# A change to a kernel

A Trainium2 kernel in Tile. Each change is traced through the code before it is run; then its result is given, and at the end why.

## The inputs

From the reference program:

~~~python
D_MODEL = 1024
BATCH = 1
SEQ = 256
DEPTH = 2
HEAD_DIM = 64
Q_BLOCK = 128
MIX_W = 256
N_BRANCH = 4
SB_HEADS = 4
NSA_HEADS = 4
NSA_GATES = 3
CMP_LEN = 32
CMP_STRIDE = 16
SEL_LEN = 64
SEL_TOPK = 16
WINDOW = 512
RET_HEADS = 4
RET_CHUNK = 128
GLA_HEADS = 4
GLA_DK = 32
GLA_DV = 64
GLA_LOWRANK = 16
GLA_TAU = 16.0
GLA_CHUNK = 64
PEER_HEADS = 8
N_KEYS = 128
N_EXPERTS = N_KEYS * N_KEYS
PEER_TOPK = 16
PEER_QDIM = 256
PEER_BLOCK = 128
DN_ALPHA = (2 * DEPTH) ** 0.25
DN_BETA = (8 * DEPTH) ** -0.25
LN_EPS = 1e-5
NEG = -1e30
IN_WIDTHS = (
    MIX_W, MIX_W, MIX_W,
    NSA_HEADS * HEAD_DIM,
    HEAD_DIM, HEAD_DIM, HEAD_DIM, HEAD_DIM, HEAD_DIM, HEAD_DIM,
    NSA_HEADS * NSA_GATES,
    MIX_W, MIX_W, MIX_W, MIX_W,
    GLA_HEADS * GLA_DK, GLA_HEADS * GLA_DK,
    GLA_HEADS * GLA_DV, GLA_HEADS * GLA_DV,
    GLA_LOWRANK,
    N_BRANCH * D_MODEL,
)
IN_TOTAL = sum(IN_WIDTHS)
kernel_name = 'hybrid_sb_nsa_ret_gla_peer_deepnorm'
def setup_inputs(seed: int = 0) -> dict:
    key = jax.random.key(seed)
    ks = jax.random.split(key, 24)
    f32 = jnp.float32
    L = DEPTH
    def nrm(k, shape, scale):
        return jax.random.normal(k, shape, f32) * scale
    return {
        'x': nrm(ks[0], (BATCH, SEQ, D_MODEL), 1.0),
        'ln_in_g': 1.0 + nrm(ks[1], (D_MODEL,), 0.02),
        'ln_in_b': nrm(ks[2], (D_MODEL,), 0.02),
        'w_in': nrm(ks[3], (L, D_MODEL, IN_TOTAL), D_MODEL ** -0.5),
        'nsa_cmp_pos': nrm(ks[4], (L, CMP_LEN, HEAD_DIM), 0.1),
        'nsa_cmp_wk': nrm(ks[5], (L, CMP_LEN * HEAD_DIM, HEAD_DIM), (CMP_LEN * HEAD_DIM) ** -0.5),
        'nsa_cmp_wv': nrm(ks[6], (L, CMP_LEN * HEAD_DIM, HEAD_DIM), (CMP_LEN * HEAD_DIM) ** -0.5),
        'ret_gn_g': 1.0 + nrm(ks[7], (L, MIX_W), 0.02),
        'ret_gn_b': nrm(ks[8], (L, MIX_W), 0.02),
        'gla_w_alpha': nrm(ks[9], (L, GLA_LOWRANK, GLA_HEADS * GLA_DK), GLA_LOWRANK ** -0.5),
        'gla_b_alpha': nrm(ks[10], (L, GLA_HEADS * GLA_DK), 0.1),
        'gla_norm_g': 1.0 + nrm(ks[11], (L, GLA_HEADS * GLA_DV), 0.02),
        'w_branch': nrm(ks[12], (L, N_BRANCH, MIX_W, D_MODEL), DN_BETA * MIX_W ** -0.5),
        'w_out': nrm(ks[13], (L, D_MODEL, D_MODEL), DN_BETA * D_MODEL ** -0.5),
        'ln1_g': 1.0 + nrm(ks[14], (L, D_MODEL), 0.02),
        'ln1_b': nrm(ks[15], (L, D_MODEL), 0.02),
        'peer_wq': nrm(ks[16], (L, D_MODEL, PEER_HEADS * PEER_QDIM), D_MODEL ** -0.5),
        'peer_keys': nrm(ks[17], (L, PEER_HEADS, 2, N_KEYS, PEER_QDIM // 2), (PEER_QDIM // 2) ** -0.5),
        'peer_u': nrm(ks[18], (L, N_EXPERTS, D_MODEL), D_MODEL ** -0.5),
        'peer_v': nrm(ks[19], (L, N_EXPERTS, D_MODEL), DN_BETA * PEER_HEADS ** -0.5),
        'ln2_g': 1.0 + nrm(ks[20], (L, D_MODEL), 0.02),
        'ln2_b': nrm(ks[21], (L, D_MODEL), 0.02),
    }
def setup_inputs(seed=0):
    import zlib
    import numpy as np
    out = dict(_drawn_inputs(seed))
    spreads = {}
    factors = {'nsa_cmp_pos': 5.289,
     'ret_gn_g': 25.381,
     'ret_gn_b': 25.373,
     'gla_w_alpha': 4.853,
     'gla_b_alpha': 8.0,
     'gla_norm_g': 24.595,
     'nsa_cmp_wk': 3.246}
    for name, (base, spread) in spreads.items():
        noise = np.random.default_rng([zlib.crc32(name.encode()), seed]).standard_normal(out[name].shape)
        drawn = base * np.exp(spread * noise) if base else spread * noise
        out[name] = jnp.asarray(drawn.astype(out[name].dtype))
    for name, factor in factors.items():
        out[name] = (out[name] * factor).astype(out[name].dtype)
    return out
~~~

## The kernel

This version passes the check below. Parts that the changes do not touch are left out, as marked.

~~~python
import math
from contextlib import ExitStack, nullcontext
import numpy as np
import concourse.bass as bass
import concourse.tile as tile
from concourse import mybir
from concourse._compat import with_exitstack
F32 = mybir.dt.float32
F32R = mybir.dt.float32r
F16 = mybir.dt.float16
I32 = mybir.dt.int32
U32 = mybir.dt.uint32
# ... lines 13 to 15 left out
PSUM = bass.MemoryType.PSUM
P = 128
S = 256
D = 1024
ND = D // P
# ... lines 21 to 24 left out
NB = 128
RUNS = [16, 8, 5, 4, 3, 2, 2, 2] + [1] * 8
NCAND = sum(RUNS)
# ... lines 28 to 43 left out
def make_consts():
# ... lines 45 to 49 left out
    s_, t_ = i[:, None], i[None, :]
# ... lines 51 to 72 left out
    for h in range(4):
        sl = 2.0 ** (-8.0 * (h + 1) / 4)
        for tb in range(2):
# ... lines 76 to 95 left out
def lay_out(x, ln_in_g, ln_in_b, w_in, nsa_cmp_pos, nsa_cmp_wk, nsa_cmp_wv, ret_gn_g, ret_gn_b,
            gla_w_alpha, gla_b_alpha, gla_norm_g, w_branch, w_out, ln1_g, ln1_b,
            peer_wq, peer_keys, peer_u, peer_v, ln2_g, ln2_b):
    A = lambda v: np.ascontiguousarray(np.asarray(v))
    w_in = A(w_in)
    L = w_in.shape[0]
# ... lines 102 to 109 left out
    wt = w_in[:, :, cols].reshape(L, ND, P, N_T + 32, P).transpose(0, 3, 2, 1, 4)
    c1 = r(512, 256) + r(1932, 256)
    c2 = r(2700, 256) + r(1216, 64) + r(1344, 64) + r(1408, 12) + r(3212, 16)
    wn1 = w_in[:, :, c1].reshape(L, 4, 2, P, 512).transpose(0, 1, 3, 2, 4)
    wn2 = w_in[:, :, c2].reshape(L, 4, 2, P, 412).transpose(0, 1, 3, 2, 4)
    pos = A(nsa_cmp_pos).reshape(L, 16, 2, 64).transpose(0, 2, 3, 1).reshape(L, P, 16)
    wk = A(nsa_cmp_wk).reshape(L, 16, P, 64).transpose(0, 2, 1, 3)
# ... lines 117 to 123 stand in the diff
    consts, masks, small = make_consts()
    d = dict(
# ... lines 126 to 132 stand in the diff
@with_exitstack
def trunk(ctx: ExitStack, tc: tile.TileContext, a: dict, out: bass.AP):
    nc = tc.nc
    L = a["wt"].shape[0]
    mm = nc.tensor.matmul
    act = nc.scalar.activation
    tt = nc.vector.tensor_tensor
    ts = nc.vector.tensor_scalar
    stt = nc.vector.scalar_tensor_tensor
    root = ctx.enter_context(tc.tile_pool(name="root", bufs=1))
    stream = ctx.enter_context(tc.tile_pool(name="stream", bufs=3))
# ... lines 144 to 149 stand in the diff
    identr = small[:, 0:128]
    iota = small[:, 128:256]
    onec = root.tile([P, 1], F32, name="onec")
    nc.vector.memset(onec, 1.0)
# ... lines 154 to 156 left out
    xh = root.tile([P, ND, S], F32R, name="xh")
    xl = root.tile([P, ND, S], F32R, name="xl")
    def bank(name):
        return psr.tile([P, 512], F32, tag="rot", name=name)
    def abank(name):
        return psa.tile([P, 512], F32, tag="att", name=name)
    def two(name):
        return psb[0].tile([P, 2, 512], F32, tag="two", name=name)
    def split(raw, hi, lo, pool=False):
        act(hi, raw, AF.Copy)
        if pool:
            nc.gpsimd.tensor_tensor(lo, raw, hi.bitcast(F32), op=ALU.subtract)
        else:
            last_lo[0] = tt(lo, raw, hi.bitcast(F32), op=ALU.subtract)
    last_lo, last_mm, ln_end = [None], [None], [None]
    def unit(src, shape=(P, D), pool=False, where=None):
        raw = stream.tile(list(shape), F32, tag="raw", name="raw")
        nc.sync.dma_start(raw, src)
        hi = (where or stream).tile(list(shape), F32R, tag="hi", name="hi")
# ... lines 176 to 181 stand in the diff
        return mm(o, al, bh, start=False, stop=stop)
    def tblock(src, o, pool=False, fresh=False):
        hi, lo = unit(src, (P, ND, P), pool)
        if fresh:
            for n, (w, x_) in enumerate(((hi, xh), (lo, xh), (hi, xl))):
                for k in range(ND):
                    last_mm[0] = mm(o, w[:, k, :], x_[:, k, :], start=n == 0 and k == 0, stop=n == 2 and k == ND - 1)
            return
        for k in range(ND):
            last_mm[0] = three(o, hi[:, k, :], lo[:, k, :], xh[:, k, :], xl[:, k, :], k == 0, k == ND - 1)
# ... lines 192 to 196 left out
    def layer_norm(get, g_src, b_src, pool, last=None):
        g = pool.tile([P, D], F32, tag="lng", name="lng", bufs=1)
        b = pool.tile([P, D], F32, tag="lnb", name="lnb", bufs=1)
        for t_, s_ in ((g, g_src), (b, b_src)):
            nc.sync.dma_start(t_, bass.AP(tensor=s_.tensor, offset=s_.offset, ap=[[0, P], [1, D]]))
        def block(tb):
            st = tiny.tile([P, 2, 6], F32, tag="lnst", name="lnst")
# ... lines 204 to 210 left out
            for k in range(2):
# ... lines 212 to 218 left out
                pt = abank("pt")
# ... lines 220 to 233 left out
    def natural(y, parts, first, last, tbs=(0, 1)):
        for tb, half in ((0, None), (1, 0), (1, 1)):
            if tb not in tbs:
                continue
            sl = slice(tb * P, (tb + 1) * P)
            for n, (ah, al, hi, lo) in enumerate(parts):
                for h in ((0, 1) if half is None else (half,)):
                    hs = slice(h * 512, h * 512 + 512)
                    o = y[tb][h]
                    mm(o, ah[:, sl], hi[:, hs], start=first and n == 0, stop=False)
                    mm(o, ah[:, sl], lo[:, hs], start=False, stop=False)
                    mm(o, al[:, sl], hi[:, hs], start=False, stop=last and n == len(parts) - 1)
# ... lines 246 to 255 stand in the diff
            tmp = eb.enter_context(tc.tile_pool(name=f"tmp{l}", bufs=1, reuse_waits="tile"))
            last_exp = [None]
            tc.keep_in_program_order(nc.scalar.preload_act_table_set("natural_log_exp_and_others"))
            def proj_pair(b0, n, dst, scale=1.0, func=AF.Copy):
                o = bank("o_t")
                for j in range(n):
                    tblock(a["wt"][l, b0 + j], o[:, j * S:(j + 1) * S])
                act(dst, o[:, :n * S].rearrange("p (j t) -> p j t", j=n) if n > 1 else o[:, :S], func, scale=scale)
            def new(name, n=2):
# ... lines 265 to 287 stand in the diff
                    act(sg, raw, AF.Sigmoid)
                nc.gpsimd.tensor_tensor(raw, raw, sg, op=ALU.mult)
            def proj(b0, n, nm, scale=1.0):
                t_ = new(nm, n)
                proj_pair(b0, n, t_, scale)
# ... lines 293 to 333 stand in the diff
                obv = ob.rearrange("p (j t) -> p j t", j=2)
                for hb in range(2):
                    z = two("z")
                    for par in range(2):
                        rows = slice(64 * par, 64 * par + 64)
                        mm(z[:, par, 0:256], sbk[rows, hb, 0:128], sbq[rows, hb, :], start=True, stop=True)
                        mm(z[:, par, 256:384], sbk[rows, hb, 128:256], sbq[rows, hb, 128:256], start=False, stop=True, skip_group_check=True)
                    zv = z[:, :, 0:384]
                    e = tmp.tile([P, 2, 384], F32, tag="sbe", name="sbe")
# ... lines 343 to 345 left out
                    sp = tmp.tile([P, 2, 384], F32, tag="sbsp", name="sbsp")
# ... lines 347 to 359 left out
                    for par in range(2):
                        rows = slice(64 * par, 64 * par + 64)
# ... lines 362 to 366 left out
            def nsa():
                blk = []
                for src, nm in ((kc0, "bk"), (vc0, "bv")):
                    b_ = at.tile([P, 16, 15], F32, name=nm)
                    sv = src.rearrange("p (b i j) -> p b i j", b=16, i=8)
                    for j in range(2):
                        rows = slice(64 * j, 64 * j + 64)
# ... lines 374 to 384 left out
                cv = abank("cv")
# ... lines 386 to 399 left out
                for tb in range(2):
                    for h in range(4):
                        base, hb = (h % 2) * 64, h // 2
                        rows = slice(base, base + 64)
# ... lines 404 to 422 left out
                pt = abank("cpt")
# ... lines 424 to 432 left out
                for br, kT in enumerate((ks, kw)):
                    pT = tmp.tile([P, 2, 4, S], F32, tag="w8", name="npT")
                    for tb in range(2):
                        w_ = (tb + 1) * P
                        sc = tmp.tile([P, 4, w_], F32, tag=f"w{2 * tb + 2}", name="nsc")
                        bk = two("nse")
                        bv_ = bk.rearrange("p r (j s) -> p r j s", j=2)
                        for par in range(2):
                            rows = slice(par * 64, par * 64 + 64)
# ... lines 442 to 463 left out
            def finish(n, og, sil_t, gi, bi):
                pt = abank("fpt")
# ... lines 466 to 477 left out
            def retention():
                dc = C("ret").rearrange("p (h t) -> p h t", h=4)
                o = abank("ro")
                ov = o.rearrange("p (b h d) -> p b h d", b=2, h=4)
                for hb in range(2):
                    z = two("rz")
                    for par in range(2):
                        rows = slice(64 * par, 64 * par + 64)
# ... lines 486 to 500 left out
                st = tiny.tile([P, 8, 6], F32, tag="rst", name="rst")
# ... lines 502 to 506 left out
                tt(ogv, ogv, mv[:, :, 0:1].to_broadcast([P, 8, 64]), op=ALU.subtract)
                tt(ogv, ogv, rs[:, :, None].to_broadcast([P, 8, 64]), op=ALU.mult)
                return lambda: finish(2, og.rearrange("p b h d -> p b (h d)"), silr, 0, 1)
            def gla():
                x0 = abank("ga")
                for tb in range(2):
                    sl = slice(tb * P, (tb + 1) * P)
                    mm(x0[:, sl], lrT[:, sl], wal, start=True, stop=False)
                    mm(x0[:, sl], C("ones")[:1, :], bal, start=False, stop=True)
                e = tmp.tile([P, S], F32, tag="gae", name="gae")
                act(e, x0[:, :S], AF.Abs)
                act(e, e, AF.Exp, scale=-1.0)
                act(e, e, AF.Ln, bias=onec)
# ... lines 520 to 526 stand in the diff
                    fa, fb = abank("gfa"), abank("gfb")
                    mm(fa, ls[:, tb, :], T[:, 0:4, :].rearrange("p j t -> p (j t)"), start=True, stop=True)
                    mm(fb[:, 0:384], ls[:, tb, :], T[:, 4:7, :].rearrange("p j t -> p (j t)"), start=True, stop=True)
# ... lines 530 to 541 stand in the diff
                    return ap.rearrange("p (g u r) -> p g u r", u=2, r=1 << j)[:, :, 1, :]
                def level(big, c0, tb, hs, j):
                    m = 1 << j
                    for hi_, h in enumerate(hs):
                        rows = slice(32 * h, 32 * h + 32)
                        mm(big[:, hi_, c0:c0 + 64].rearrange("p (g r) -> p g r", r=m), kf[tb][rows, j, :], upper(qf[tb][rows, j, :], j),
# ... lines 548 to 553 left out
                for hp in range(2):
                    hs = (2 * hp, 2 * hp + 1)
                    for tb in range(2):
                        sl = slice(tb * P, (tb + 1) * P)
                        big = two("big")
                        for hi_, h in enumerate(hs):
                            rows = slice(32 * h, 32 * h + 32)
# ... lines 561 to 569 left out
                    for hi_, h in enumerate(hs):
                        rows = slice(32 * h, 32 * h + 32)
# ... lines 572 to 575 left out
                o = abank("go")
                ov = o.rearrange("p (b h d) -> p b h d", b=2, h=4)
                for h in range(4):
                    vv = lambda sb: v2[:, sb, h * 64:(h + 1) * 64]
                    mm(ov[:, 0, h, :], atts[0][:, h, :], vv(0), start=True, stop=True)
                    mm(ov[:, 1, h, :], atts[1][:, h, :], vv(1), start=True, stop=False)
                    mm(ov[:, 1, h, :], atto[:, h, :], vv(0), start=False, stop=True)
                sq = tmp.tile([P, 8, 64], F32, tag="w2", name="gsq")
                act(sq, o.rearrange("p (g d) -> p g d", g=8), AF.Square)
                ms = tiny.tile([P, 8], F32, tag="gms", name="gms")
                nc.vector.tensor_reduce(ms, sq, axis=AX.X, op=ALU.add)
                ts(ms, ms, 1.0 / 64, None, op0=ALU.mult)
                rs = rsqrt_eps(ms, [P, 8], "gn")
                og = tmp.tile([P, 2, 4, 64], F32, tag="og", name="og2")
# ... lines 590 to 596 stand in the diff
            def load_consts(k):
                o = COFF[GROUPS[k][0]][0]
                w = sum(COFF[n][1] for n in GROUPS[k])
                t_ = at.tile([P, w], F32, name="cs" + k)
                nc.sync.dma_start(t_, a["consts"][:, o:o + w])
                for n in GROUPS[k]:
                    cst[n] = t_[:, COFF[n][0] - o:COFF[n][0] - o + COFF[n][1]]
            C = lambda n: cst[n]
            ident = identr
            load_consts("a")
            wal = at.tile([16, P], F32, name="wal")
            nc.sync.dma_start(wal, a["walpha"][l])
            bal = at.tile([1, P], F32, name="bal")
# ... lines 610 to 612 left out
            chan = at.tile([P, 3, 2], F32, name="chan")
            nc.sync.dma_start(chan, a["chan"][l])
            lrT = at.tile([16, S], F32, name="lrT")
            pl = abank("pl")
            for tb in range(2):
                nc.tensor.transpose(pl[:16, tb * P:(tb + 1) * P], v2[:, tb, 396:412], identr)
            act(lrT, pl[:16, :S], AF.Copy)
            ng = at.tile([P, 2, 12], F32, name="ng")
            act(ng, v2[:, :, 384:396], AF.Exp, scale=-1.0)
            ts(ng, ng, 1.0, None, op0=ALU.add)
            nc.vector.reciprocal(ng, ng)
            end = gla()
# ... lines 625 to 637 stand in the diff
            kv = proj(6, 1, "kv")
            kk = proj(7, 1, "kk")
            halves = {}
            for nm, src, r0 in (("kc0", kv, 0), ("vc0", kv, 64), ("ks", kk, 0), ("kw", kk, 64)):
                t_ = new(nm, 1)
                for q in (0, 64):
                    nc.sync.dma_start(t_[q:q + 64, :], src[r0:r0 + 64, :])
                halves[nm] = t_
# ... lines 646 to 652 left out
            silr = proj(14, 2, "rg")
            end = retention()
            silu(silg)
            silu(silr)
# ... lines 657 to 687 stand in the diff
            Q = NB // 4
            def expert_act(e2, B, pool):
                o = bank("o_u")
                for i in range(2):
                    tblock(a["u"][l, 2 * e2 + i], o[:, i * S:(i + 1) * S], pool and i == 1)
                j = e2 % Q
                act(B[:, 2 * j:2 * j + 2, :], o.rearrange("p (j t) -> p j t", j=2), AF.Gelu)
            with ExitStack() as es2:
                kp = es2.enter_context(tc.tile_pool(name=f"kp{l}", bufs=1, reuse_waits="tile"))
                tv = kp.tile([P, 2, 8, 2, 16], F32, name="tv")
                ti = kp.tile([P, 2, 8, 2, 16], U32, name="ti")
                steps = []
                def advance(budget):
                    with tc.issue_after(last_lo[0].ins):
                        while steps and budget > 0:
                            cost, f = steps.pop(0)
                            budget -= cost
                            f()
                def top16(v_, i_, s_, n, tag):
                    def first():
                        nc.vector.max(v_[:, 0:8], s_)
                        nc.vector.max_index(i_[:, 0:8], v_[:, 0:8], s_)
                    def second():
                        s2 = kp.tile([P, n], F32, tag=tag, name=tag, bufs=2)
                        nc.vector.match_replace(s2, v_[:, 0:8], s_, -3e38)
# ... lines 713 to 742 stand in the diff
                df = kp.tile([P, 16, 2, 16], F32, name="df")
                cv = kp.tile([P, 16, NCAND], F32, name="cv")
                bv = kp.tile([P, 16, 16], F32, name="bv")
                bp = kp.tile([P, 16, 16], U32, name="bp")
                mx = kp.tile([P, 16], F32, name="mx")
                full = lambda n: kp.tile([P, 16, 16], F32, name=n)
                pos, rank, f1, f2 = full("bpf"), full("rank"), full("f1"), full("f2")
                def prep():
                    nc.vector.tensor_copy(tf, ti)
                    tt(df[:, :, :, 1:16], tfv[:, :, :, 1:16], tfv[:, :, :, 0:15], op=ALU.subtract)
                def cand(dst, src, o, a0, na, nb_):
# ... lines 754 to 766 stand in the diff
                    act(bv, bv, AF.Exp)
                    nc.vector.tensor_reduce(mx, bv, axis=AX.X, op=ALU.add)
                    nc.vector.reciprocal(mx, mx)
                    tt(bv, bv, mx[:, :, None].to_broadcast([P, 16, 16]), op=ALU.mult)
                def begin():
                    nc.vector.tensor_copy(pos, bp)
                    nc.vector.tensor_copy(f1, tfv[:, :, 0, 0:1].to_broadcast([P, 16, 16]))
                    nc.vector.tensor_copy(f2, tfv[:, :, 1, 0:1].to_broadcast([P, 16, 16]))
                    nc.vector.tensor_copy(rank, pos)
                def walk(src, acc, at_, diff):
                    def f():
                        d = kp.tile([P, 16, 16], F32, tag="walk", name="walk", bufs=4)
                        stt(d, src, float(at_), diff, op0=ALU.is_ge, op1=ALU.mult)
                        tt(acc, acc, d, op=ALU.add)
                    return f
                def run_of(at_, n):
                    def f():
                        d = kp.tile([P, 16, 16], F32, tag="walk", name="walkr", bufs=4)
                        ts(d, pos, float(at_), float(n), op0=ALU.is_ge, op1=ALU.mult)
                        tt(rank, rank, d, op=ALU.subtract)
                    return f
                def index():
                    g32 = kp.tile([P, S], F32, name="g32")
                    for src, dst in ((f1, i1T), (f2, i2T), (bv, g32)):
                        pt = abank("pt2")
                        for tb in range(2):
                            nc.tensor.transpose(pt[:, tb * P:(tb + 1) * P], src[:, 8 * tb:8 * tb + 8, :].rearrange("p h k -> p (h k)"), identr)
# ... lines 794 to 815 stand in the diff
                expert_act(e2, B0, False)
                index()
                for e3 in range(e2 + 1, Q):
                    expert_act(e3, B0, False)
            ep2 = es.enter_context(tc.tile_pool(name=f"ep2{l}", bufs=1, reuse_waits="tile"))
            B1 = ep2.tile([P, NB // 2, S], F32, name="B1")
            def spread(t8, half):
                o = abank("o_g2")
                for q in range(2):
                    t0 = 8 * t8 + 4 * q
                    m2 = ep2.tile([P, 4, P], F16, tag="m2", name="m2", bufs=2)
                    me = ep2.tile([P, 4, P // 2], F16, tag="me", name="me", bufs=2)
                    m1 = ep2.tile([P, 2, 4, P // 2], F16, tag="m1", name="m1", bufs=2)
# ... lines 829 to 838 left out
            def spread_to(e2, half):
                for t8 in range(*(min(S // 8, -(-(e * (S // 8)) // (Q - 2))) for e in (e2, e2 + 1))):
                    spread(t8, half)
            for e2 in range(Q):
                expert_act(Q + e2, B1, False)
                spread_to(e2, 0)
            y = accumulators(es, f"pye{l}")
            def outputs(e2s, pool, where):
                parts = []
                for e2 in e2s:
                    ah = pool.tile([P, 2, S], F32R, tag="ah", name="ah")
                    al = pool.tile([P, 2, S], F32R, tag="al", name="al")
                    split((B0, B1)[e2 // Q][:, 2 * (e2 % Q):2 * (e2 % Q) + 2, :], ah, al)
# ... lines 852 to 860 stand in the diff
            es5 = es.enter_context(ExitStack())
            vp = es5.enter_context(tc.tile_pool(name=f"vp{l}", bufs=2))
            for e2 in range(Q):
                outputs([e2], vp, None)
# ... lines 865 to 886 stand in the diff
    nc = _bacc.Bacc("TRN2", target_bir_lowering=False, num_devices=1)
    arrays, args = {}, {}
    for name, v in lay_out(**inputs).items():
        arrays[f"in_{name}_dram"] = v
        args[name] = nc.dram_tensor(f"in_{name}_dram", v.shape, mybir.dt.from_np(v.dtype), kind="ExternalInput").ap()
    out = nc.dram_tensor("out_0_dram", (S, D), F32, kind="ExternalOutput").ap()
# ... lines 893 to 895 left out
    return r.results[0]["out_0_dram"].reshape(1, S, D)
~~~

## The check

Each version is built for the chip and then run in the instruction-level simulator with its race detector on. The run must end, and the outputs must be finite and agree with the reference within bounds. A version can fail by a data race, a semaphore race, a deadlock, NaN or inf, wrong values, a read of memory that it has not written, or a refusal by the build. The simulator fills memory that was never written with NaN and refuses most reads of bytes that still belong to an earlier tile. Tile gives a tile its slot at its first write; tiles of one tag take their slots in the order in which the code first writes them, while other ready work may be reordered; a deadlock over slots is found when the kernel is built.

## Change 1, to the kernel above

~~~diff
--- before.py
+++ after.py
@@ -117,7 +117,8 @@
     wv = A(nsa_cmp_wv).reshape(L, 16, P, 64).transpose(0, 2, 1, 3)
     chan = np.stack([A(ret_gn_g).reshape(L, 2, P), A(ret_gn_b).reshape(L, 2, P),
                      A(gla_norm_g).reshape(L, 2, P)], axis=1).transpose(0, 3, 1, 2)
-    wq = A(peer_wq).reshape(L, ND, P, 16, P).transpose(0, 3, 2, 1, 4)
+    wq = A(peer_wq).reshape(L, ND, P, 16, P).transpose(0, 3, 2, 1, 4)[:, 4:]
+    wq0 = A(peer_wq)[:, :, :512].reshape(L, 4, 2, P, 512).transpose(0, 1, 3, 2, 4)
     keys = A(peer_keys).transpose(0, 4, 1, 2, 3).reshape(L, P, 16, P)
     u = A(peer_u).reshape(L, NB, P, ND, P).transpose(0, 1, 4, 3, 2)
     v = A(peer_v).reshape(L, NB, P, D)
@@ -126,7 +127,7 @@
         x=A(x).reshape(S, D), ln_in_g=A(ln_in_g), ln_in_b=A(ln_in_b), wt=wt, wn1=wn1, wn2=wn2, pos=pos, wk=wk, wv=wv,
         chan=chan, walpha=A(gla_w_alpha), balpha=A(gla_b_alpha).reshape(L, 1, P),
         wbr=A(w_branch).reshape(L, 4, 2, P, D), wout=A(w_out).reshape(L, ND, P, D),
-        ln1_g=A(ln1_g), ln1_b=A(ln1_b), wq=wq, keys=keys, u=u, v=v, ln2_g=A(ln2_g), ln2_b=A(ln2_b),
+        ln1_g=A(ln1_g), ln1_b=A(ln1_b), wq=wq, wq0=wq0, keys=keys, u=u, v=v, ln2_g=A(ln2_g), ln2_b=A(ln2_b),
         consts=consts, masks=masks, small=small,
     )
     return {k: np.ascontiguousarray(a) for k, a in d.items()}
@@ -144,6 +145,10 @@
     psr = ctx.enter_context(tc.tile_pool(name="psr", bufs=2, space=PSUM))
     psa = ctx.enter_context(tc.tile_pool(name="psa", bufs=2, space=PSUM))
     psb = [None]
+    nx = [None, None]
+    def open_nx(l):
+        nx[1] = ExitStack()
+        nx[0] = nx[1].enter_context(tc.tile_pool(name=f"nx{l}", bufs=1, side="right", reuse_waits="tile"))
     tiny = ctx.enter_context(tc.tile_pool(name="tiny", bufs=2))
     small = root.tile([P, 256], F32, name="small")
     nc.sync.dma_start(small, a["small"])
@@ -176,6 +181,17 @@
         lo = (where or stream).tile(list(shape), F32R, tag="lo", name="lo")
         split(raw, hi, lo, pool)
         return hi, lo
+    def ahead(src, w, pool=False):
+        return [unit(src[k2], (P, 2, w), pool and k2 > 1, nx[0] if k2 == 3 else None) for k2 in range(4)]
+    def rows(us, o, w, ks_=(0, 1, 2, 3), tbs=(0, 1)):
+        for tb in tbs:
+            sl = slice(tb * P, (tb + 1) * P)
+            for k2, (hi, lo) in zip(ks_, us):
+                for j in range(2):
+                    k = 2 * k2 + j
+                    mm(o[:, tb, :w], xh[:, k, sl], hi[:, j, :], start=k == 0, stop=False)
+                    mm(o[:, tb, :w], xh[:, k, sl], lo[:, j, :], start=False, stop=False)
+                    last_mm[0] = mm(o[:, tb, :w], xl[:, k, sl], hi[:, j, :], start=False, stop=k == ND - 1)
     def three(o, ah, al, bh, bl, start, stop):
         mm(o, ah, bh, start=start, stop=False)
         mm(o, ah, bl, start=False, stop=False)
@@ -246,10 +262,12 @@
     def accumulators(es, name):
         py = es.enter_context(tc.tile_pool(name=name, bufs=1, space=PSUM, reuse_waits="tile"))
         return [[py.tile([P, 512], F32, name=f"y{tb}{h}") for h in range(2)] for tb in range(2)]
-    def mixing(l):
+    def mixing(l, us):
         with ExitStack() as es:
             mg = es.enter_context(tc.tile_pool(name=f"mg{l}", bufs=1, side="right"))
             mix = mg.tile([P, ND, S], F32, name="mix")
+            mh = mg.tile([P, ND, S], F32R, name="mh")
+            ml = mg.tile([P, ND, S], F32R, name="ml")
             eb = es.enter_context(ExitStack())
             psb[0] = eb.enter_context(tc.tile_pool(name=f"psb{l}", bufs=2, space=PSUM, reuse_waits="tile"))
             at = eb.enter_context(tc.tile_pool(name=f"at{l}", bufs=1, reuse_waits="tile"))
@@ -265,23 +283,14 @@
                 return at.tile([P, n, S] if n > 1 else [P, S], F32, name=name)
             v1 = at.tile([P, 2, 512], F32, name="v1")
             v2 = at.tile([P, 2, 412], F32, name="v2")
-            def nchunk(src, dst, w, guard=False):
-                o2 = two("o_n")
-                for ks_ in ((0, 1), (2, 3)):
-                    us = []
-                    for k2 in ks_:
-                        with tc.issue_after(ln_end[0].ins) if guard and k2 else nullcontext():
-                            us.append(unit(src[l, k2], (P, 2, w)))
-                    for tb in range(2):
-                        sl = slice(tb * P, (tb + 1) * P)
-                        o = o2[:, tb, :w]
-                        for k2, (hi, lo) in zip(ks_, us):
-                            for j in range(2):
-                                k = 2 * k2 + j
-                                mm(o, xh[:, k, sl], hi[:, j, :], start=k == 0, stop=False)
-                                mm(o, xh[:, k, sl], lo[:, j, :], start=False, stop=False)
-                                mm(o, xl[:, k, sl], hi[:, j, :], start=False, stop=k == ND - 1)
-                act(dst, o2[:, :, :w], AF.Copy)
+            def nchunk(src, dst, w, us=None):
+                o = two("o_n")
+                if us:
+                    rows(us, o, w)
+                else:
+                    for ks_ in ((0, 1), (2, 3)):
+                        rows([unit(src[k2], (P, 2, w)) for k2 in ks_], o, w, ks_)
+                act(dst, o[:, :, :w], AF.Copy)
             def silu(raw):
                 sg = tmp.tile([P, 2, S], F32, tag="sg", name="sg")
                 with tc.issue_after(last_exp[0].ins):
@@ -293,41 +302,50 @@
                 return t_
             oT = {}
             def out_split(n, src):
-                hi = at.tile([P, 2, S], F32R, tag="oh", name="oh", bufs=4)
-                lo = at.tile([P, 2, S], F32R, tag="ol", name="ol", bufs=4)
+                hi = at.tile([P, 2, S], F32R, tag="oh", name="oh", bufs=3)
+                lo = at.tile([P, 2, S], F32R, tag="ol", name="ol", bufs=3)
                 split(src, hi, lo)
                 oT[n] = (hi, lo)
             gates = {}
-            def gate_blocks(n):
+            def sigmoid(n):
+                with tc.issue_after(last_exp[0].ins):
+                    act(gates[n], gates[n], AF.Sigmoid)
+            def gate_blocks(n, prev=None):
                 g = at.tile([P, ND, S], F32, tag="gates", name="gates", bufs=2)
                 for j in range(4):
                     o = bank("o_m")
                     for i in range(2):
                         tblock(a["wt"][l, N_T + 8 * n + 2 * j + i], o[:, i * S:(i + 1) * S])
                     act(g[:, 2 * j:2 * j + 2, :], o.rearrange("p (j t) -> p j t", j=2), AF.Copy)
+                    if j == 0 and prev is not None:
+                        sigmoid(prev)
                 gates[n] = g
             first = []
-            def merge(n):
-                with tc.issue_after(last_exp[0].ins):
-                    act(gates[n], gates[n], AF.Sigmoid)
+            def merge(n, following=None):
                 us = [unit(a["wbr"][l, n, c]) for c in range(2)]
+                if following is not None:
+                    sigmoid(following)
                 oh, ol = oT[n]
-                for dp in range(4):
-                    o = bank("o_p")
-                    for i in range(2):
-                        d = 2 * dp + i
+                for d4 in range(2):
+                    o = two("o_p")
+                    for i in range(4):
+                        d = 4 * d4 + i
                         for c in range(2):
                             hi, lo = us[c]
-                            three(o[:, i * S:(i + 1) * S], hi[:, d * P:(d + 1) * P], lo[:, d * P:(d + 1) * P],
+                            three(o[:, i // 2, (i % 2) * S:(i % 2 + 1) * S], hi[:, d * P:(d + 1) * P], lo[:, d * P:(d + 1) * P],
                                   oh[:, c, :], ol[:, c, :], c == 0, c == 1)
-                    ov = o.rearrange("p (j t) -> p j t", j=2)
-                    g_ = gates[n][:, 2 * dp:2 * dp + 2, :]
-                    m_ = mix[:, 2 * dp:2 * dp + 2, :]
-                    if not first:
-                        tt(m_, ov, g_, op=ALU.mult)
-                    else:
-                        tt(g_, ov, g_, op=ALU.mult)
+                    ov = o.rearrange("p r (j t) -> p (r j) t", j=2)
+                    for q in range(2) if n == 2 else (None,):
+                        sl = slice(4 * d4, 4 * d4 + 4) if q is None else slice(4 * d4 + 2 * q, 4 * d4 + 2 * q + 2)
+                        oq = ov if q is None else ov[:, 2 * q:2 * q + 2, :]
+                        g_, m_ = gates[n][:, sl, :], mix[:, sl, :]
+                        if not first:
+                            tt(m_, oq, g_, op=ALU.mult)
+                            continue
+                        tt(g_, oq, g_, op=ALU.mult)
                         (nc.gpsimd.tensor_tensor if n != 2 else tt)(m_, m_, g_, op=ALU.add)
+                        if n == 2:
+                            split(m_, mh[:, sl, :], ml[:, sl, :])
                 first.append(n)
             def stick_breaking():
                 ob = abank("ob")
@@ -520,7 +538,8 @@
                 ls = at.tile([P, 2, P], F32, name="ls")
                 stt(ls.rearrange("p b k -> p (b k)"), x0[:, :S], 0.0, e, op0=ALU.min, op1=ALU.subtract)
                 T = C("glat").rearrange("p (j t) -> p j t", j=9)
-                qf, kf = [], []
+                qkf = [at.tile([P, 2, 8, P], F32, tag="gates", name=nm, bufs=2) for nm in ("qf", "kf")]
+                qf, kf = ([t_[:, tb] for tb in range(2)] for t_ in qkf)
                 for tb in range(2):
                     sl = slice(tb * P, (tb + 1) * P)
                     f = tmp.tile([P, 8, P], F32, tag="w4", name="gf")
@@ -530,12 +549,8 @@
                     mm(fb[:, 384:512], ls[:, tb, :], T[:, 7 + tb, :], start=True, stop=True)
                     act(f[:, 0:4, :], fa.rearrange("p (j t) -> p j t", j=4), AF.Exp)
                     act(f[:, 4:8, :], fb.rearrange("p (j t) -> p j t", j=4), AF.Exp)
-                    q_ = at.tile([P, 8, P], F32, tag="qf", name="qf", bufs=2)
-                    k_ = at.tile([P, 8, P], F32, tag="kf", name="kf", bufs=2)
-                    tt(q_, f, gq[:, None, sl].to_broadcast([P, 8, P]), op=ALU.mult)
-                    tt(k_, f, gk[:, None, sl].to_broadcast([P, 8, P]), op=ALU.mult)
-                    qf.append(q_)
-                    kf.append(k_)
+                    tt(qf[tb], f, gq[:, None, sl].to_broadcast([P, 8, P]), op=ALU.mult)
+                    tt(kf[tb], f, gk[:, None, sl].to_broadcast([P, 8, P]), op=ALU.mult)
                 atts = [at.tile([P, 4, P], F32, name=f"att{tb}") for tb in range(2)]
                 atto = at.tile([P, 4, P], F32, name="atto")
                 def upper(ap, j):
@@ -590,7 +605,7 @@
                 tt(og.rearrange("p b h d -> p (b h) d"), o.rearrange("p (g d) -> p g d", g=8),
                    rs[:, :, None].to_broadcast([P, 8, 64]), op=ALU.mult)
                 return lambda: finish(3, og.rearrange("p b h d -> p b (h d)"), silg, 2, None)
-            nchunk(a["wn2"], v2, 412, True)
+            nchunk(None, v2, 412, us)
             gk = proj(0, 1, "gk")
             gq = proj(1, 1, "gq", 32 ** -0.5)
             cst = {}
@@ -625,13 +640,13 @@
             sbk = proj(2, 2, "sbk")
             sbq = proj(4, 2, "sbq", 0.125)
             load_consts("b")
-            nchunk(a["wn1"], v1, 512)
+            nchunk(a["wn1"][l], v1, 512)
             stick_breaking()
             end_gla = end
             load_consts("c")
             wk = tmp.tile([P, 16, 64], F32, tag="w8", name="wk")
             nc.sync.dma_start(wk, a["wk"][l])
-            wv = at.tile([P, 16, 64], F32, name="wv")
+            wv = tmp.tile([P, 16, 64], F32, tag="w4", name="wv")
             nc.sync.dma_start(wv, a["wv"][l])
             pos = at.tile([P, 16], F32, name="pos")
             nc.sync.dma_start(pos, a["pos"][l])
@@ -657,31 +672,29 @@
             gate_blocks(3)
             with tc.issue_after(last_mm[0].ins):
                 end_gla()
-                end()
             for n, m in ((0, 3), (1, 0), (2, 1)):
-                gate_blocks(n)
-                merge(m)
+                gate_blocks(n, m)
+                if n == 2:
+                    with tc.issue_after(last_mm[0].ins):
+                        end()
+                merge(m, 2 if n == 2 else None)
             merge(2)
             eb.close()
             mg2 = es.enter_context(tc.tile_pool(name=f"mg2{l}", bufs=1, reuse_waits="tile"))
-            mh = mg2.tile([P, ND, S], F32R, name="mh")
-            ml = mg2.tile([P, ND, S], F32R, name="ml")
-            for k in range(4):
-                split(mix[:, 2 * k:2 * k + 2, :], mh[:, 2 * k:2 * k + 2, :], ml[:, 2 * k:2 * k + 2, :])
             y = accumulators(es, f"pyo{l}")
-            wo = es.enter_context(tc.tile_pool(name=f"wo{l}", bufs=ND - 1, reuse_waits="tile"))
+            wo = es.enter_context(tc.tile_pool(name=f"wo{l}", bufs=ND, reuse_waits="tile"))
             ln = layer_norm(residual(y), a["ln1_g"][l], a["ln1_b"][l], mg2)
-            us = [unit(a["wout"][l, k], where=None if k < 1 else wo) for k in range(ND)]
+            us = [unit(a["wout"][l, k], where=wo) for k in range(ND)]
             parts = [(mh[:, k, :], ml[:, k, :], *us[k]) for k in range(ND)]
+            us = ahead(a["wq0"][l], 512)
             for tb in range(2):
                 natural(y, parts, True, True, (tb,))
                 ln(tb)
-    def experts(l, last):
+            return us
+    def experts(l, us, last):
         with ExitStack() as es:
             ep = es.enter_context(tc.tile_pool(name=f"ep{l}", bufs=1, reuse_waits="tile"))
             eb = es.enter_context(ExitStack())
-            bp0 = eb.enter_context(tc.tile_pool(name=f"bp{l}", bufs=1, side="right", reuse_waits="tile"))
-            B0 = bp0.tile([P, NB // 2, S], F32, name="B0")
             i1T = ep.tile([P, S], F16, name="i1T")
             i2T = ep.tile([P, S], F16, name="i2T")
             gT = ep.tile([P, 2, S], F16, name="gT")
@@ -713,30 +726,54 @@
                         nc.vector.max(v_[:, 8:16], s2)
                         nc.vector.max_index(i_[:, 8:16], v_[:, 8:16], s2)
                     return [(0.4 if n > 64 else 0.25, first), (0.6 if n > 64 else 0.35, second)]
+                psx = es2.enter_context(tc.tile_pool(name=f"psx{l}", bufs=1, space=PSUM))
+                o0 = psx.tile([P, 2, 512], F32, name="o_q0")
+                later = []
+                qs, kts = {}, {}
+                def turn(tb):
+                    pt = psx.tile([P, 512], F32, name=f"qt{tb}")
+                    for j in range(4):
+                        nc.tensor.transpose(pt[:, j * P:(j + 1) * P], qn[:, tb, j * P:(j + 1) * P], identr)
+                    act(qs[0][:, tb], pt.rearrange("p (j t) -> p j t", j=4), AF.Copy)
+                def scores(g):
+                    for tb in range(2):
+                        s_ = abank("s")
+                        for j in range(4):
+                            q = qs[0][:, tb, j, :] if g == 0 else qs[g][j // 2][:, j % 2, tb * P:(tb + 1) * P]
+                            mm(s_[:, j * P:(j + 1) * P], q, kts[g][:, j, :], start=True, stop=True)
+                        sc = kp.tile([P, 4, P], F32, tag="sc", name="sc", bufs=8)
+                        act(sc, s_.rearrange("p (j n) -> p j n", j=4), AF.Copy)
+                        for j in range(4):
+                            h, p_ = (4 * g + j) // 2, j % 2
+                            steps.extend(top16(tv[:, tb, h, p_, :], ti[:, tb, h, p_, :], sc[:, j, :], P, "s2"))
+                rows(us, o0, 512)
+                qn = kp.tile([P, 2, 512], F32, name="qn")
+                qs[0] = kp.tile([P, 2, 4, P], F32, name="q0")
+                for tb in range(2):
+                    act(qn[:, tb], o0[:, tb], AF.Copy)
+                later = [lambda: turn(0), lambda: turn(1), lambda: scores(0)]
                 for g in range(4):
-                    kt = kp.tile([P, 4, P], F32, tag="kt", name="kt", bufs=2)
-                    nc.sync.dma_start(kt, a["keys"][l, :, 4 * g:4 * g + 4, :])
-                    sb_ = [abank("s0"), abank("s1")]
-                    for jp in range(2):
+                    kts[g] = kp.tile([P, 4, P], F32, tag="kt", name="kt", bufs=3)
+                    nc.sync.dma_start(kts[g], a["keys"][l, :, 4 * g:4 * g + 4, :])
+                    qs.setdefault(g, [])
+                    for jp in range(2 if g else 0):
                         o = bank("o_q")
                         for i in range(2):
-                            with tc.issue_after(ln_end[0].ins) if g == 0 and (jp or i) else nullcontext():
-                                tblock(a["wq"][l, 4 * g + 2 * jp + i], o[:, i * S:(i + 1) * S], i == 1 and g > 0, g + jp + i == 0)
+                            tblock(a["wq"][l, 4 * (g - 1) + 2 * jp + i], o[:, i * S:(i + 1) * S], i == 1)
+                            if later:
+                                with tc.issue_after(last_mm[0].ins):
+                                    later.pop(0)()
                             advance(1.3)
-                        q = kp.tile([P, 2, S], F32, tag="q", name="q", bufs=2)
+                        q = kp.tile([P, 2, S], F32, tag="q", name="q", bufs=3)
                         act(q, o.rearrange("p (j t) -> p j t", j=2), AF.Copy)
-                        if jp == 0:
-                            q0 = q
-                    with tc.issue_after(last_mm[0].ins):
-                        for j in range(4):
-                            for tb in range(2):
-                                mm(sb_[tb][:, j * P:(j + 1) * P], (q0, q)[j // 2][:, j % 2, tb * P:(tb + 1) * P], kt[:, j, :], start=True, stop=True)
-                    for tb in range(2):
-                        sc = kp.tile([P, 4, P], F32, tag="sc", name="sc", bufs=8)
-                        act(sc, sb_[tb].rearrange("p (j n) -> p j n", j=4), AF.Copy)
-                        for j in range(4):
-                            h, p_ = (4 * g + j) // 2, j % 2
-                            steps += top16(tv[:, tb, h, p_, :], ti[:, tb, h, p_, :], sc[:, j, :], P, "s2")
+                        qs[g].append(q)
+                    if g:
+                        later.append(lambda g=g: scores(g))
+                    else:
+                        nx[1].close()
+                bp0 = eb.enter_context(tc.tile_pool(name=f"bp{l}", bufs=1, side="right", reuse_waits="tile"))
+                B0 = bp0.tile([P, NB // 2, S], F32, name="B0")
+                rest = []
                 tf = kp.tile([P, 2, 8, 2, 16], F32, name="tf")
                 tfv = tf.rearrange("p b h s k -> p (b h) s k")
                 tvv = tv.rearrange("p b h s k -> p (b h) s k")
@@ -754,13 +791,13 @@
                     return lambda: tt(dst[:, :, o:o + na * nb_].rearrange("p g (i j) -> p g i j", i=na),
                                       src[:, :, 0, a0:a0 + na, None].to_broadcast([P, 16, na, nb_]),
                                       src[:, :, 1, None, 0:nb_].to_broadcast([P, 16, na, nb_]), op=ALU.add)
-                steps.append((0.8, prep))
+                rest.append((0.8, prep))
                 o = 0
                 for a0, na, nb_ in ((0, 1, 16), (1, 1, 8), (2, 1, 5), (3, 1, 4), (4, 1, 3), (5, 3, 2), (8, 8, 1)):
-                    steps.append((0.2, cand(cv, tvv, o, a0, na, nb_)))
+                    rest.append((0.2, cand(cv, tvv, o, a0, na, nb_)))
                     o += na * nb_
                 for g in range(16):
-                    steps += top16(bv[:, g, :], bp[:, g, :], cv[:, g, :], NCAND, "c2")
+                    rest += top16(bv[:, g, :], bp[:, g, :], cv[:, g, :], NCAND, "c2")
                 def softmax():
                     nc.vector.tensor_copy(mx, bv[:, :, 0])
                     tt(bv, bv, mx[:, :, None].to_broadcast([P, 16, 16]), op=ALU.subtract)
@@ -794,22 +831,28 @@
                         act(dst, pt[:, :S], AF.Copy, scale=GSCALE if src is bv else 1.0)
                     nc.vector.tensor_copy(gT[:, 0, :], g32)
                     tt(gT[:, 1, :], g32, gT[:, 0, :], op=ALU.subtract)
-                steps.append((0.3, begin))
+                rest.append((0.3, begin))
                 wide = lambda k, j: df[:, :, k, j:j + 1].to_broadcast([P, 16, 16])
                 st = 0
                 for j in range(1, 16):
                     st += RUNS[j - 1]
-                    steps.append((0.6, run_of(st, RUNS[j - 1])))
+                    rest.append((0.6, run_of(st, RUNS[j - 1])))
                 st = 0
                 for j in range(1, 16):
                     st += RUNS[j - 1]
-                    steps.append((0.7, walk(pos, f1, st, wide(0, j))))
-                steps.append((1.5, softmax))
+                    rest.append((0.7, walk(pos, f1, st, wide(0, j))))
+                rest.append((1.5, softmax))
                 for j in range(1, 16):
-                    steps.append((0.7, walk(rank, f2, j, wide(1, j))))
+                    rest.append((0.7, walk(rank, f2, j, wide(1, j))))
                 e2 = 0
-                while steps:
+                while steps or later or rest:
+                    if not later:
+                        steps += rest
+                        rest = []
                     expert_act(e2, B0, e2 % 2 == 0)
+                    if later:
+                        with tc.issue_after(last_mm[0].ins):
+                            later.pop(0)()
                     advance(2.1)
                     e2 += 1
                 assert e2 < Q
@@ -852,9 +895,11 @@
                     for i in range(2):
                         parts.append((ah[:, i, :], al[:, i, :], *unit(a["v"][l, 2 * e2 + i], where=where)))
                 if len(e2s) > 1:
+                    us = None if last is not None else ahead(a["wn2"][l + 1], 412)
                     for tb in range(2):
                         natural(y, parts, False, True, (tb,))
                         ln(tb)
+                    return us
                 else:
                     for n, p_ in enumerate(parts):
                         natural(y, [p_], e2s[0] == 0 and n == 0, False)
@@ -865,22 +910,26 @@
                 spread_to(e2, 1)
             es5.close()
             eb.close()
+            if last is None:
+                open_nx(l + 1)
             vq = es.enter_context(tc.tile_pool(name=f"vq{l}", bufs=4, side="right", reuse_waits="tile"))
             for e2 in range(Q, 2 * Q - 2):
                 outputs([e2], vq, vq)
             ln = layer_norm(residual(y), a["ln2_g"][l], a["ln2_b"][l], vq, last)
-            outputs([2 * Q - 2, 2 * Q - 1], vq, vq)
+            return outputs([2 * Q - 2, 2 * Q - 1], vq, vq)
     with ExitStack() as es0:
         p0 = es0.enter_context(tc.tile_pool(name="p0", bufs=1))
         xin = p0.tile([P, 2, D], F32, name="xin")
         for tb in range(2):
             nc.sync.dma_start(xin[:, tb, :], a["x"][tb * P:(tb + 1) * P, :])
         ln0 = layer_norm(lambda tb, k: xin[:, tb, k * 512:(k + 1) * 512], a["ln_in_g"], a["ln_in_b"], p0)
-        for tb in range(2):
-            ln0(tb)
+        ln0(0)
+        open_nx(0)
+        with tc.issue_after(ln_end[0].ins):
+            us = ahead(a["wn2"][0], 412, True)
+        ln0(1)
     for l in range(L):
-        mixing(l)
-        experts(l, out if l == L - 1 else None)
+        us = experts(l, mixing(l, us), out if l == L - 1 else None)
 def kernel(**inputs):
     import concourse.bacc as _bacc
     from concourse.bass_utils import run_bass_kernel_spmd as _run
~~~

### Trace

1. Hunks in order.
- `lay_out`: `wq` loses its first four blocks; new `wq0` is [L, 4, P, 2, 512].
- Trunk: `open_nx`, a right-side pool, bufs=1.
- `ahead` (four `unit`s, the last in `nx`) and `rows` (matmuls into `o[:, tb, :w]`).
- `mixing(l, us)`: `mh`, `ml` move into `mg`; `nchunk` is rewritten.
- `oh`/`ol` bufs 4 to 3; `sigmoid` split out; `merge` uses `two("o_p")`, and n == 2 splits into `mh`/`ml`.
- `gla`: `qf`, `kf` share tag "gates".
- `wv` moves to `tmp` tag "w4".
- Tail of `mixing`: `end()` moves, `wo` gets ND bufs, `ahead(wq0)`.
- `experts`: `psx`, `turn`, `scores`, `later`, `rest`; `B0` opens later.
- `outputs` calls `ahead(wn2[l + 1])`; the main loop threads `us`.

2. Does `wq0` feed the right rows? `reshape(L, 4, 2, P, 512).transpose(0, 1, 3, 2, 4)` puts model row (2·k2+j)·128+p at [k2, p, j]. `rows` uses `k = 2 * k2 + j` against `xh[:, k, sl]`, which matches. The result is tokens by 512 queries, the first four 128-wide blocks. For g = 1, jp = 0, i = 0 the index `4 * (g - 1) + ...` is 0 in a `wq` cut by `[:, 4:]`, which is old block 4. For g = 3, jp = i = 1 it is 11, old block 15 and the last one. Agreed.

3. PSUM flags in `rows`. Bank tb gets `start=k == 0` on one matmul only, the first; tb = 1 lives in the other bank of the pair. With `nchunk`'s two passes, `ks_` (2, 3) gives k = 4..7 with no start, and `stop` at k = 7. The PSUM page of the Trainium skill says `first_mm` clears the whole bank × quadrants, so a second start would harm an open group; none exists here.

4. `merge`: i = 0 and 1 fall in bank 0 at columns 0 and 256, i = 2 and 3 in bank 1. The start for i = 1 clears bits while i = 0 is already complete, and data stays. `"p r (j t) -> p (r j) t"` merges strides 512 and 256 cleanly. `tt(m_, oq, g_)` has one PSUM input; the GpSimd add reads only `m_` and `g_`, both SBUF. `two` comes from `psb`, still open, since `eb.close()` follows `merge(2)`.

5. Is every gate passed through sigmoid exactly once, before use? `gate_blocks(0, 3)` does 3, `gate_blocks(1, 0)` does 0, `gate_blocks(2, 1)` does 1, `merge(1, 2)` does 2. Each precedes its own `merge`. The "gates" slots run qf, kf, 3, 0, 1, 2. Gate 3 takes qf's slot after GLA's matmuls; gate 1 takes 3's after `merge(3)`; gate 2 takes 0's after `merge(0)`. The shape [P, 2, 8, P] is 2048 elements, equal to ND·S. No cycle.

6. Four `oh` tiles in three slots: can the fourth block? `end()` produces branch 2 and is now emitted after `gate_blocks(2, 1)`, when `merge(3)` and `merge(0)` have already been emitted. So two holders are releasable, whichever was written first among the stick-breaking, NSA and GLA results. `oT[2]` is first read in `merge(2)`, later still. The retention `og` now lives longer; nothing printed in `gate_blocks` or `merge` allocates from `tmp`.

7. `wv` under "w4", one slot. The earlier holder is `gf`, done in `gla`; the later printed one is `nsc` at tb = 1, which follows `cv`. The lines 374 to 384, 386 to 399 and 404 to 422 are left out, so `wv`'s last read is unseen; the printed shape (load, then compress, then attention) raises no conflict. Size is 4 KiB in both uses.

8. Stream slots: `ahead` holds three `hi`/`lo` pairs in `stream` and a fourth in `nx`. Does any `unit` come between it and `rows`? Layer 0: `ln0(1)` follows, with no printed `unit`; then `nchunk(None, v2, 412, us)` is the first consumer. End of `mixing`: all eight `wout` units keep `hi` and `lo` in `wo` and come before `ahead`, and no `unit` follows `ahead` until `rows(us, o0, 512)`. End of `experts`: the four last units use `where=vq` with bufs 4, and `ahead` precedes only `natural` and `ln`. The fourth `raw` waits for the first split only. In `nx`, the second `hi` waits for the wn2 rows, already emitted.

9. Pool nesting on the right side: nx, mg, close mg, close nx (after `rows`), bp, close bp, nx for l+1, vq, close vq. That is a stack. On the last layer nothing is reopened.

10. Space in `mixing`: added are `mh`+`ml` 16384 bytes and `nx` 2·4096 = 8192, together 24576. Removed from `at` are qf/kf, 4·4096 = 16384 (the shared slots existed), `wv` 4096, and one `oh` and one `ol`, 4096: 24576. Equal. In `experts`, `kp` grows by 12 KiB while `B0` opens after `nx` closes; that phase's total cannot be formed fully, but `kp` near 60 KiB, `B0` 64 KiB and `stream` 36 KiB leave room.

11. PSUM in `experts`: psr 2, psa 2, `o_q0` 2, `qt0` and `qt1` 2, total 8 banks. `pye` opens after `es2` ends and takes the 4.

12. `later` by hand. g = 0: kts[0], nothing computed. g = 1: tblocks pop turn(0), turn(1), scores(0); the fourth finds the list empty. Then scores(1) is appended and popped after the first tblock of g = 2; scores(2) likewise in g = 3; scores(3) pops after `expert_act(0)`. `q` with 3 bufs: (1,0), (1,1), (2,0); (2,1) reuses (1,0) after scores(1); (3,0) reuses (1,1); (3,1) reuses (2,0) after scores(2). `kt` 3 bufs: kts[3] reuses kts[0] after scores(0). `sc`: eight tiles in eight slots. No early overwrite or wait cycle.

13. `turn` writes `qs[0][:, tb]` as dims by tokens; `scores` reads `qs[0][:, tb, j, :]` as stationary with keys moving, giving tokens by keys, the same orientation as `q[...]` for g > 0. `qn` is written by `act` before either lambda runs.

14. Does `assert e2 < Q` hold? Four `scores` cost 32; `rest` costs 0.8+1.4+9.6+0.3+9+10.5+1.5+10.5 = 43.6. Ten useful `advance(1.3)` calls take about 15. The 60.6 left over 2.1 needs at most 29 trips, below 32. `rest` enters only at e2 = 1, after scores(3), so `prep` cannot run before the last `top16`. `steps += rest` mutates the list that `advance` pops.

15. Names: `rows` as a slice is local to nested functions in the printed code, so `nchunk` and `experts` see the function. `ln_end[0]` is set in left-out lines of `block`; it is needed after `ln0(0)`, and its setting is unseen.

16. Weighing: no printed line yields a fault. The riskiest new access is `wv` in the single "w4" slot, followed by the long-held `ahead` tiles; the latter close with `rows(us, o0, 512)` ahead of any other stream unit, the former with `cv` coming before `nsc`. The forecast is a pass.

Verdict before the run: it passes the check (chance of passing: 80 in 100).

### Result

The version passed the check.

## Why change 1 passed

A near version read memory that it had not written, or went out of bounds:

~~~text
RuntimeError: Attempt to read data for sbuf tensor ti_3017 (id: 362) accessed memory that's potentially conflicting with
  - lnb_2776 (line 215, id: 315)
~~~

From that version to this one:

~~~diff
--- before.py
+++ after.py
@@ -774,4 +774,5 @@
                 bp0 = eb.enter_context(tc.tile_pool(name=f"bp{l}", bufs=1, side="right", reuse_waits="tile"))
                 B0 = bp0.tile([P, NB // 2, S], F32, name="B0")
+                rest = []
                 tf = kp.tile([P, 2, 8, 2, 16], F32, name="tf")
                 tfv = tf.rearrange("p b h s k -> p (b h) s k")
@@ -791,11 +792,11 @@
                                       src[:, :, 0, a0:a0 + na, None].to_broadcast([P, 16, na, nb_]),
                                       src[:, :, 1, None, 0:nb_].to_broadcast([P, 16, na, nb_]), op=ALU.add)
-                steps.append((0.8, prep))
+                rest.append((0.8, prep))
                 o = 0
                 for a0, na, nb_ in ((0, 1, 16), (1, 1, 8), (2, 1, 5), (3, 1, 4), (4, 1, 3), (5, 3, 2), (8, 8, 1)):
-                    steps.append((0.2, cand(cv, tvv, o, a0, na, nb_)))
+                    rest.append((0.2, cand(cv, tvv, o, a0, na, nb_)))
                     o += na * nb_
                 for g in range(16):
-                    steps += top16(bv[:, g, :], bp[:, g, :], cv[:, g, :], NCAND, "c2")
+                    rest += top16(bv[:, g, :], bp[:, g, :], cv[:, g, :], NCAND, "c2")
                 def softmax():
                     nc.vector.tensor_copy(mx, bv[:, :, 0])
@@ -831,19 +832,22 @@
                     nc.vector.tensor_copy(gT[:, 0, :], g32)
                     tt(gT[:, 1, :], g32, gT[:, 0, :], op=ALU.subtract)
-                steps.append((0.3, begin))
+                rest.append((0.3, begin))
                 wide = lambda k, j: df[:, :, k, j:j + 1].to_broadcast([P, 16, 16])
                 st = 0
                 for j in range(1, 16):
                     st += RUNS[j - 1]
-                    steps.append((0.6, run_of(st, RUNS[j - 1])))
+                    rest.append((0.6, run_of(st, RUNS[j - 1])))
                 st = 0
                 for j in range(1, 16):
                     st += RUNS[j - 1]
-                    steps.append((0.7, walk(pos, f1, st, wide(0, j))))
-                steps.append((1.5, softmax))
+                    rest.append((0.7, walk(pos, f1, st, wide(0, j))))
+                rest.append((1.5, softmax))
                 for j in range(1, 16):
-                    steps.append((0.7, walk(rank, f2, j, wide(1, j))))
+                    rest.append((0.7, walk(rank, f2, j, wide(1, j))))
                 e2 = 0
-                while steps or later:
+                while steps or later or rest:
+                    if not later:
+                        steps += rest
+                        rest = []
                     expert_act(e2, B0, e2 % 2 == 0)
                     if later:
~~~

`prep` copies all of `ti` with `nc.vector.tensor_copy(tf, ti)`, so all 32 `top16` chains (64 steps) must be emitted before it. `advance` pops `steps` from the front. The change defers `scores`: after `for g in range(4)`, `later` still holds `scores(3)`, whose 8 chains (16 steps) enter `steps` only when it is popped after `expert_act(0)`.

`if not later: steps += rest` keeps this right. At e2 = 0 `later` is non-empty, so `rest`, headed by `prep`, is appended at e2 = 1, behind those chains.

The near version put `prep` straight into `steps`, before the loop that pops `scores(3)`. By the printed budgets about 9.0 of older work stood ahead of it, and the last 8 chains stood behind it. Program order therefore placed the read of `ti` before the writes for heads 6 and 7. The message says a read of `ti_3017` met memory potentially conflicting with `lnb_2776`, an earlier layer-norm tile; it does not name the reading instruction, but the copy in `prep` is the only read of `ti` in the printed code.

The rule is from the code: a dependency tracker can order a read only after writes already issued, so the queue's order must be the data's order. The kernel before the change was safe because each group's `top16` entered `steps` inside the g loop, before `prep` was appended.

On a chip. No chip run of this version is shown, and a pass in the simulator leaves that open.

The trace in hindsight. The forecast was right. Step 14 decided it: "`rest` enters only at e2 = 1, after scores(3), so `prep` cannot run before the last `top16`". That is exactly what the near version lacked, although step 16 ranked `wv` and the `ahead` tiles as riskier.

Recounted: 32 + 43.6 = 75.6; ten calls spend 15; 60.6 / 2.1 needs at most 29 trips, below 32. Space is 24576 bytes both ways, and PSUM is 8 banks. 

Step 7 rested on left-out lines for the last read of `wv`, and step 15 for `ln_end[0]`. The pass settles both for the simulator, along with the space that step 10 could not total.

To carry over. When work that feeds a first-in-first-out list is deferred, check that every producer enters the list before any consumer of the whole tile, counting the producers still held back when the consumer is appended.
